# A change to a kernel

A Trainium2 kernel in raw Bass. Each change is traced through the code before it is run; then its result is given, and at the end why.

## The inputs

From the reference program:

~~~python
D_MODEL = 1024
BATCH = 1
SEQ = 1024
DEPTH = 1
FOX_HEADS = 8
FOX_HEAD_DIM = 64
FOX_WIDTH = FOX_HEADS * FOX_HEAD_DIM
Q_BLOCK = 128
RWKV_HEADS = 8
RWKV_HEAD_DIM = 64
RWKV_WIDTH = RWKV_HEADS * RWKV_HEAD_DIM
DECAY_LORA = 64
AAA_LORA = 64
GATE_LORA = 128
LN_X_EPS = 64e-5
N_BRANCHES = 2
SHIFT_WIDTH = 3 * RWKV_WIDTH + DECAY_LORA + AAA_LORA + GATE_LORA
IN_SPLITS = [FOX_WIDTH, 2 * FOX_WIDTH, 3 * FOX_WIDTH, 3 * FOX_WIDTH + FOX_HEADS,
             3 * FOX_WIDTH + FOX_HEADS + SHIFT_WIDTH]
D_IN = 3 * FOX_WIDTH + FOX_HEADS + SHIFT_WIDTH + N_BRANCHES * D_MODEL
RWKV_SPLITS = [RWKV_WIDTH, 2 * RWKV_WIDTH, 3 * RWKV_WIDTH, 3 * RWKV_WIDTH + DECAY_LORA,
               3 * RWKV_WIDTH + DECAY_LORA + AAA_LORA]
N_GROUPS = 4
EXPERTS_PER_GROUP = 8
N_EXPERTS = N_GROUPS * EXPERTS_PER_GROUP
TOP_K = 2
D_EXPERT = 512
MOE_BLOCK = 128
NORM_EPS = 1e-6
kernel_name = 'fox_rwkv7_hmoe_adaln_block'
~~~

The reference program's inputs, by name, type and shape:

~~~text
x: float32 [1, 1024, 1024]
c: float32 [1, 1024]
ada_w: float32 [1, 1024, 6144]
ada_b: float32 [1, 6144]
norm1_g: float32 [1, 1024]
w_in: float32 [1, 1024, 5384]
fox_forget_b: float32 [1, 8]
shift_mu: float32 [1, 1792]
rwkv_w0: float32 [1, 512]
rwkv_w2: float32 [1, 64, 512]
rwkv_a0: float32 [1, 512]
rwkv_a2: float32 [1, 64, 512]
rwkv_g2: float32 [1, 128, 512]
rwkv_k_k: float32 [1, 512]
rwkv_k_a: float32 [1, 512]
rwkv_r_k: float32 [1, 8, 64]
ln_x_g: float32 [1, 512]
ln_x_b: float32 [1, 512]
w_out_fox: float32 [1, 512, 1024]
w_out_rwkv: float32 [1, 512, 1024]
w_o: float32 [1, 1024, 1024]
norm2_g: float32 [1, 1024]
router_group_w: float32 [1, 1024, 4]
router_group_b: float32 [1, 4]
router_expert_w: float32 [1, 1024, 32]
router_expert_b: float32 [1, 32]
exp_w1: float32 [1, 32, 1024, 512]
exp_w3: float32 [1, 32, 1024, 512]
exp_w2: float32 [1, 32, 512, 1024]
final_g: float32 [1024]
~~~

## The kernel

This version passes the check below. Parts that the changes do not touch are left out, as marked.

~~~python
from contextlib import ExitStack
import numpy as np
import concourse.bass as bass
from concourse import mybir
F32 = mybir.dt.float32
F32R = mybir.dt.float32r
I32 = mybir.dt.int32
ALU = mybir.AluOpType
ACT = mybir.ActivationFunctionType
AX = mybir.AxisListType
P = 128
D = 1024
S = 1024
TT = S // P
# ... lines 15 to 18 left out
NC5 = 512
# ... lines 20 to 37 left out
PERIOD = 6
STATIC = 3
BIGS = E // 2 + 1
INNER = (E - STATIC) // PERIOD
INNER_MAX = INNER + 5
# ... lines 43 to 49 left out
class Signals:
# ... lines 51 to 60 left out
    def next_stage(self, stage):
# ... lines 62 to 64 left out
        with self.nc.Block(f"{stage}_cleared") as block:
            @block.gpsimd
            def _(pool):
# ... lines 68 to 72 left out
        self.sig, self.ring = sig, ring
# ... lines 74 to 115 left out
        last = nc.tensor.matmul(out, a_lo, b_hi, start=False, stop=(i == n - 1))
    return last
def front(nc, sig, bank, const, keep, ins, dram, weights):
    h_hi, h_lo, c_silu, mod_bc, ring, w_f = (keep[n] for n in ("h_hi", "h_lo", "c_silu", "mod_bc", "ring", "w_f"))
# ... lines 120 to 125 left out
    with ExitStack() as ctx:
        sb = lambda name, shape, dt=F32: ctx.enter_context(nc.sbuf_tensor(name, shape, dt))
        def over(*specs):
            with ExitStack() as place:
                return [place.enter_context(nc.sbuf_tensor(name, shape, dt)) for name, shape, dt in specs]
# ... lines 131 to 146 left out
        c_col, gb_col, cols, ss, gb_rows = (small[:, int(i):int(j)] for i, j in zip(ends, ends[1:]))
# ... lines 148 to 175 left out
        def _(sp):
# ... lines 177 to 199 left out
        def _(pool):
# ... lines 201 to 207 left out
            pool.dma_start(mod_bc[:, 4, :], ins["norm2_g"].partition_broadcast(P).rearrange("p a n -> p (a n)")).then_inc(sig("g2_in"), 16)
# ... lines 209 to 216 left out
            for m in range(RWKV_TILES + 1):
                if m < RWKV_TILES:
                    i, cols, n = rwkv_part(m)
# ... lines 220 to 223 left out
                    pool.dma_start(shifted[:, m % 2, 0:n], dram["p_rwkv"][i * P:(i + 1) * P, cols]).then_inc(sig(f"prev_in{m % 2}"), 16)
                if m >= 1:
                    i, cols, n = rwkv_part(m - 1)
                    pool.wait_ge(sig("shift_sum"), m)
                    pool.dma_start(dram["p_mix"][i * P:(i + 1) * P, cols], shifted[:, (m - 1) % 2, 0:n]).then_inc(sig(f"mix_out{(m - 1) % 2}"), 16)
# ... lines 229 to 231 left out
        def _(dve):
            link = Link(dve, sig("dve_link_p"))
            tt, stt, ts = nc.vector.tensor_tensor, nc.vector.scalar_tensor_tensor, nc.vector.tensor_scalar
# ... lines 235 to 239 left out
            def shift(m):
                i, cols, n = rwkv_part(m)
# ... lines 242 to 247 left out
                tt(new, new, mu_bc[:, cols], ALU.mult).then_inc(sig("shift_scaled"), 1)
# ... lines 249 to 258 left out
            def mean_square(t):
                dve.wait_ge(sig("x_ss"), t + 1)
                ts(ss[:, t:t + 1], ss[:, t:t + 1], 1.0 / D, EPS, ALU.mult, ALU.add).then_inc(sig("x_ms"), 1)
# ... lines 262 to 264 left out
            def low(n):
                k, half = n % KT, n // KT
                dve.wait_ge(sig("h_hi"), n + 1)
                if by_dve(n):
                    ts(full[:, 2 * (n // 2 % 2), :], flip_bank(n), cols[:, KT + k:KT + k + 1], cols[:, k:k + 1], ALU.mult, ALU.add).then_inc(sig("h_full0"), 1)
# ... lines 270 to 299 left out
            tt(cols, bank[0][:, 0:2 * KT], gb_col[:, 0:2 * KT], ALU.add).then_inc(sig("cols_biased"), 1)
            dve.wait_ge(sig("cols_biased"), 1)
            tt(cols, bank[0][:, 2 * KT:4 * KT], cols, ALU.add).then_inc(sig("cols_sum"), 1)
            dve.wait_ge(sig("cols_sum"), 1)
            stt(out=cols[:, KT:2 * KT], in0=cols[:, KT:2 * KT], scalar=1.0, in1=gb_col[:, 2 * KT:3 * KT], op0=ALU.add, op1=ALU.mult).then_inc(sig("cols_ready"), 1)
# ... lines 305 to 334 left out
            for j in range(len(proj)):
                kind, num, _ = proj[j]
# ... lines 337 to 364 left out
        def _(act):
            def high(j):
# ... lines 367 to 371 left out
                nc.scalar.activation(w_of(w_hi, j)[:, :, 0:n], ring[:, i % 2, :, 0:n], ACT.Copy).then_inc(sig("w_hi"), 1)
            def square(t):
# ... lines 374 to 376 left out
                nc.scalar.activation(sq[:], x_in[:, t, :], ACT.Square, accum_out=ss[:, t:t + 1]).then_inc(sig("x_ss"), 1)
            def features(n):
                k, half = n % KT, n // KT
                act.wait_ge(sig("x_flipped"), n + 1)
                nc.scalar.activation(h_hi[:, k, half * NC5:(half + 1) * NC5], flip_bank(n), ACT.Identity,
                                     scale=cols[:, KT + k:KT + k + 1], bias=cols[:, k:k + 1]).then_inc(sig("h_hi"), 1)
                if not by_dve(n):
                    if n >= 4:
                        act.wait_ge(sig("h_lo"), n - 3)
                    nc.scalar.activation(full[:, 2 * (n // 2 % 2) + 1, :], flip_bank(n), ACT.Identity,
                                         scale=cols[:, KT + k:KT + k + 1], bias=cols[:, k:k + 1]).then_inc(sig("h_full1"), 1)
# ... lines 388 to 394 left out
            nc.scalar.activation(wf_r[:, 0], w_f[:], ACT.Copy).then_inc(sig("wf_hi"), 1)
# ... lines 396 to 398 left out
            for piece in range(KT // 2):
                ks = slice(2 * piece, 2 * piece + 2)
                nc.scalar.activation(w_hi[0][:, ks, :], ring[:, weights.turn["q", 0] % 2, ks, :], ACT.Copy).then_inc(sig("w0_hi"), 1)
# ... lines 402 to 405 left out
            def forget(half):
# ... lines 407 to 413 left out
                nc.scalar.activation(f_abs, f_abs, ACT.Exp, scale=-1.0).then_inc(sig("f_exp"), 1)
                act.wait_ge(sig("f_exp"), half + 1)
                nc.scalar.activation(f_abs, f_abs, ACT.Ln, bias=1.0).then_inc(sig("f_ln"), 1)
                if half:
                    act.wait_ge(sig("ncum"), 2)
                    nc.scalar.activation(f_work[0:H].bitcast(F32R), ncum[:], ACT.Copy).then_inc(sig("ncum_hi"), 1)
# ... lines 420 to 424 left out
            for j, (kind, num, src) in enumerate(proj):
                n = src.shape[2]
                if j == SUM_BEFORE:
                    for i in range(8):
                        act.wait_ge(sig("bc_full"), i + 1)
                        nc.scalar.activation(mod_dst(4 + i), bc_bank(i), ACT.Copy).then_inc(sig("bc_evac"), 1)
                for i in range(8):
# ... lines 432 to 434 left out
                    if kind in ("q", "k"):
# ... lines 436 to 439 left out
                        nc.scalar.activation(stage_r[:, fill % 3, 0, :], ps, ACT.Copy, scale=HD ** -0.5 if kind == "q" else 1.0).then_inc(sig("proj_evac"), 1)
# ... lines 441 to 444 left out
                    else:
# ... lines 446 to 453 left out
                        nc.scalar.activation(stage[:, b, 0:n], ps[:, 0:n], ACT.Sigmoid if kind == "gate" else ACT.Copy).then_inc(sig("proj_evac"), 1)
# ... lines 455 to 470 left out
        def _(pe):
# ... lines 472 to 495 left out
                    last = nc.tensor.transpose(flip_bank(n)[:, t * P:(t + 1) * P], x_in[:, half * HALF + t, k * P:(k + 1) * P], const["ident"][:])
# ... lines 497 to 519 left out
            nc.tensor.transpose(bank[7][:, 0:3 * KT], gb_rows, const["ident"][0:3 * KT, 0:3 * KT]).then_inc(sig("gb_flipped"), 1)
# ... lines 521 to 566 left out
def attend(nc, sig, bank, const, keep, ins, dram, ready, qk_even):
    psum = const["psum"]
# ... lines 569 to 573 left out
    with ExitStack() as ctx:
# ... lines 575 to 601 left out
        def _(sp):
# ... lines 603 to 630 left out
        def _(pool):
# ... lines 632 to 638 left out
        def _(pe):
# ... lines 640 to 670 left out
                        last = nc.tensor.transpose(bank[4 + part][:, i * P:(i + 1) * P], probs[:, e, n % 2, k * P:(k + 1) * P], const["ident"][:])
# ... lines 672 to 699 left out
        def _(act):
            def exponent(e):
                def piece(n):
# ... lines 703 to 707 left out
                    nc.scalar.activation(probs[:, e, n % 2, 0:width(n)], scores(e)[:, 0:width(n)], ACT.Exp,
                                         bias=neg_max[:, e, n:n + 1], accum_out=row_sum[:, e, n:n + 1]).then_inc(sig(f"probs{e}"), 1)
                return piece
            def evacuate(e, part):
                def piece(n):
# ... lines 713 to 718 left out
                    nc.scalar.activation(probs_t[:, e, n % 2, lo:lo + m], bank[4 + part][:, 0:m], ACT.Copy).then_inc(sig(f"probs_t{e}{part}"), 1)
                return piece
            act.wait_ge(sig("att_const"), 2)
            nc.scalar.activation(causal_r[:], causal[:], ACT.Copy).then_inc(sig("mask_r"), 1)
            nc.scalar.activation(ident_r[:], const["ident"][:], ACT.Copy).then_inc(sig("mask_r"), 1)
# ... lines 724 to 730 left out
        def _(dve):
# ... lines 732 to 795 left out
        b.update(w_route=sb("w_route", [P, KT, G + E]), b_route=sb("b_route", [P, G + E]), logits_t=sb("logits_t", [G + E, S]), ms=sb("ow_ms", [P, TT]))
# ... lines 797 to 851 left out
def recur(nc, sig, bank, const, keep, ins, ready, raw, dram, tm_fm, w_out_hi, w_out_lo, late):
    ident, psum = const["ident"], const["psum"]
    PAIRS = H // 2
    with ExitStack() as ctx:
# ... lines 856 to 906 left out
        def slot(h):
# ... lines 908 to 927 left out
        def _(sp):
# ... lines 929 to 1033 left out
        def _(pool):
# ... lines 1035 to 1073 left out
        def _(act):
            def copy(out, ps, name):
                nc.scalar.activation(out, ps, ACT.Copy).then_inc(sig(name), 1)
            def lora_in(t):
# ... lines 1078 to 1083 left out
                nc.scalar.activation(lora[:, P:2 * P], c[:, P:2 * P], ACT.Tanh, scale=0.5).then_inc(sig("lora"), 1)
# ... lines 1085 to 1089 left out
            def decay_tanh(t):
                act.wait_ge(sig("z_biased"), t + 1)
                nc.scalar.activation(sw[:], sw[:], ACT.Tanh, scale=0.5).then_inc(sig("z_tanh"), 1)
            def rate_tanh(t):
                act.wait_ge(sig("a_biased"), t + 1)
                nc.scalar.activation(aa[:], aa[:], ACT.Tanh, scale=0.5).then_inc(sig("a_tanh"), 1)
            def decay_in(t):
# ... lines 1097 to 1099 left out
                nc.scalar.activation(p_in[:], bank[4], ACT.Exp, scale=-EXPM05).then_inc(sig("p_in"), 1)
            def decay_inverse(t):
# ... lines 1102 to 1104 left out
                nc.scalar.activation(p_inv[:], bank[4], ACT.Exp, scale=EXPM05).then_inc(sig("p_inv"), 1)
            def decay_before(t):
# ... lines 1107 to 1109 left out
                nc.scalar.activation(p_ex[:], bank[5], ACT.Exp, scale=-EXPM05).then_inc(sig("p_ex"), 1)
            def chunk_decay(t):
# ... lines 1112 to 1114 left out
                nc.scalar.activation(p_end[:, t % 4, :], bank[4][:, 0:H], ACT.Exp, scale=-EXPM05).then_inc(sig("p_end"), 1)
# ... lines 1116 to 1127 left out
            def key_squares(t):
# ... lines 1129 to 1131 left out
                nc.scalar.activation(sq_k[:], kk[:], ACT.Square).then_inc(sig("kk_sq"), 1)
            def y_squares(t):
# ... lines 1134 to 1136 left out
                nc.scalar.activation(sq_y[:], y[:, t % 2, :], ACT.Square).then_inc(sig("y_sq"), 1)
            def expand(kind):
                def piece(t):
# ... lines 1140 to 1146 left out
                    for b in range(CHUNK // BS):
                        nc.scalar.activation(into[:, :, b * BS:(b + 1) * BS], compact[:, kind], ACT.Copy,
                                             scale=block_mask[:, b:b + 1]).then_inc(sig(f"expanded{kind}"), 1)
# ... lines 1150 to 1262 left out
        def _(pe):
            mm = nc.tensor.matmul
# ... lines 1265 to 1272 left out
            def logits(t):
# ... lines 1274 to 1276 left out
                mm(bank[5], lora_t[0:LORA, 0:P], lora_w[0:LORA, :], start=True, stop=True).then_inc(sig("z_full"), 1)
                mm(bank[4], lora_t[LORA:2 * LORA, 0:P], lora_w[LORA:2 * LORA, :], start=True, stop=True).then_inc(sig("a_full"), 1)
# ... lines 1279 to 1335 left out
            def gates(t):
                pe.wait_ge(sig("gram"), 4 * (t + 1))
                mm(bank[4], lora_t[:, P:2 * P], gate_w[:], start=True, stop=True).then_inc(sig("g_full"), 1)
# ... lines 1339 to 1430 left out
            def branches(t):
                pe.wait_ge(sig("o_fox_lo"), t + 1)
                pe.wait_ge(sig("o_rwkv_lo"), t + 1)
                for half in range(2):
                    cols = slice(half * NC5, (half + 1) * NC5)
# ... lines 1436 to 1501 left out
        def _(dve):
            link = Link(dve, sig("dve_link_r"))
            tt, stt, ts = nc.vector.tensor_tensor, nc.vector.scalar_tensor_tensor, nc.vector.tensor_scalar
            def mark(ins, name, count):
                ins.then_inc(sig(name), 1)
                dve.wait_ge(sig(name), count)
# ... lines 1508 to 1512 left out
            def unit_keys(t):
                r, k, _ = rkv(t)
# ... lines 1515 to 1536 left out
            def rates(t):
                r, k, _ = rkv(t)
# ... lines 1539 to 1541 left out
            def rated_keys(t):
                r, k, _ = rkv(t)
                link(stt(out=kp[:], in0=kp[:], scalar=1.0, in1=k, op0=ALU.add, op1=ALU.mult))
                link(tt(aa[:], aa[:], kk[:], ALU.mult))
            def vectors(i):
                def piece(t):
                    r, k, _ = rkv(t)
# ... lines 1549 to 1551 left out
                    if i == 0:
                        dve.wait_ge(sig("p_ex"), t + 1)
                        stt(out=out, in0=kk[:], scalar=-1.0, in1=p_ex[:], op0=ALU.mult, op1=ALU.mult).then_inc(sig("tm"), 1)
# ... lines 1555 to 1561 left out
            def bonuses(t):
                r, k, _ = rkv(t)
# ... lines 1564 to 1621 left out
            def gate_both(t):
                dve.wait_ge(sig(f"gates_in{t % 2}"), 16 * (t // 2 + 1))
                for half in range(2):
                    cols = slice(half * NC5, (half + 1) * NC5)
# ... lines 1626 to 1629 left out
                    tt(m, bank[4 + 2 * half], g[:, cols], ALU.mult).then_inc(sig("fox_gated"), 1)
# ... lines 1631 to 1676 left out
def load_rows(sp, sig, raw, first, src):
    src = src.rearrange("(k p) n -> p k n", p=P)
    for k in range(0, src.shape[1], 2):
        sp.dma_start(raw[:, first + k:first + k + 2, :], src[:, k:k + 2, :]).then_inc(sig(f"raw_in{(first + k) // 2}"), 16)
def outward(nc, sig, bank, const, keep, ins, dram, late, w_o_hi):
    ident, psum = const["ident"], const["psum"]
    mod_bc, logits = keep["mod_bc"], keep["logits"]
    GE = G + E
    with ExitStack() as ctx:
        x_in, x_mid, h_mid, squares, h_t = (late[n] for n in ("ow_x", "ow_x_mid", "ow_h_mid", "ow_squares", "ow_h_t"))
        w_route, b_route, logits_t, ms = (late[n] for n in ("w_route", "b_route", "logits_t", "ms"))
# ... lines 1688 to 1692 left out
        def _(sp):
            for t in range(TT):
                if t >= 2:
                    sp.wait_ge(sig("x_mid"), t - 1)
# ... lines 1697 to 1703 left out
        def _(pool):
            for t in range(TT):
                pool.wait_ge(sig("ow_ms"), t + 1)
                nc.gpsimd.tensor_tensor(ms[:, t:t + 1], ms[:, t:t + 1], const["neghalf"][:, 0:1], ALU.pow).then_inc(sig("ow_rstd"), 1)
                pool.dma_start(dram["x_mid"][t * P:(t + 1) * P, :], x_mid[:, t % 2, :]).then_inc(sig(f"x_mid_out{t % 2}"), 16)
# ... lines 1709 to 1720 left out
        def _(pe):
# ... lines 1722 to 1756 left out
            def turn_logits(t):
                pe.wait_ge(sig("logits_t"), t + 1)
                nc.tensor.transpose(bank[7][:, t * GE:(t + 1) * GE], logits_t[:, t * P:(t + 1) * P], ident[0:GE, 0:GE]).then_inc(sig("logits_flipped"), 1)
# ... lines 1760 to 1770 left out
        def _(act):
            def copy(out, src, name):
                nc.scalar.activation(out, src, ACT.Copy).then_inc(sig(name), 1)
# ... lines 1774 to 1779 left out
            for s in range(TT + 1):
# ... lines 1781 to 1785 left out
                if s < TT:
                    act.wait_ge(sig("x_mid"), s + 1)
                    if s >= 1:
                        act.wait_ge(sig("h_ss"), s)
                    nc.scalar.activation(squares[:], x_mid[:, s % 2, :], ACT.Square, accum_out=ms[:, s:s + 1]).then_inc(sig("h_ss"), 1)
# ... lines 1791 to 1794 left out
        def _(dve):
            tt, stt, ts = nc.vector.tensor_tensor, nc.vector.scalar_tensor_tensor, nc.vector.tensor_scalar
# ... lines 1797 to 1799 left out
            def residual(t):
# ... lines 1801 to 1807 left out
                tt(xm, w_o_banks(t), mod_bc[:, 0, :], ALU.mult).then_inc(sig("w_o_read"), 1)
                dve.wait_ge(sig("w_o_read"), t + 1)
                tt(xm, xm, x_in[:, t % 2, :], ALU.add).then_inc(sig("x_mid"), 1)
                dve.wait_ge(sig("h_ss"), t + 1)
                ts(ms[:, t:t + 1], ms[:, t:t + 1], 1.0 / D, EPS, ALU.mult, ALU.add).then_inc(sig("ow_ms"), 1)
                dve.wait_ge(sig("ow_rstd"), t + 1)
                stt(out=by_turn(hm), in0=by_row(xm), scalar=ms[:, t:t + 1], in1=by_row(mod_bc[:, 2, :]), op0=ALU.mult, op1=ALU.mult).then_inc(sig("h_scaled"), 1)
                dve.wait_ge(sig("h_scaled"), t + 1)
                tt(by_turn(hm), by_turn(hm), by_row(mod_bc[:, 1, :]), ALU.add).then_inc(sig("h_mid"), 1)
# ... lines 1817 to 1828 left out
def routing(nc, sig, bank, const, keep, dram):
    logits, dest, pair_w = keep["logits"], keep["dest"], keep["pair_w"]
    psum = const["psum"]
    BIG = 1024.0
    with ExitStack() as ctx:
        sb = lambda name, shape, dt=F32: ctx.enter_context(nc.sbuf_tensor(name, shape, dt))
        ones = sb("rt_ones", [P, P])
        before = sb("rt_before", [P, P])
# ... lines 1837 to 1893 left out
    def route_pool(pool):
        link = Link(pool, sig("pool_link_t"))
        count = lambda ap, pattern, base=0, cm=0: link(nc.gpsimd.iota(ap, pattern, base=base, channel_multiplier=cm, allow_small_or_imprecise_dtypes=True))
# ... lines 1897 to 1908 left out
        for e in range(STATIC):
            link(nc.gpsimd.memset(size_bias[:, e:e + 1], float(E * S << STATIC - e)))
# ... lines 1911 to 1913 left out
        count(steps[:], [[MAIN, S // MAIN]])
        count(rounds[:], [[PERIOD, PERIOD]])
        count(own[:, 0:1], [[1, 1]], 0, 1)
        count(own[:, 1:2], [[1, 1]], -E, 1)
# ... lines 1918 to 1921 left out
        count(iota_r[:], [[1, MAIN]])
        count(iota_u[:], [[1, UNITS_ALL]])
        count(pair[:], [[S, 2], [P, TT]], 1, 1)
# ... lines 1925 to 1930 left out
        for par in range(2):
            link(nc.gpsimd.tensor_copy(idx[:, 0, par:par + 1], keep["row_token"][:, par:par + 1]))
            nc.gpsimd.tensor_tensor(keep["ex_spare"][:], const["neghalf"][:, 0:1], const["neghalf"][:, 0:1], ALU.mult)
            pool.indirect_dma_start(x_in[:, par, :], None, dram["h_mid"], bass.IndirectOffsetOnAxis(ap=idx[:, 0, par:par + 1], axis=0),
                                    bounds_check=S - 1, oob_is_err=False).then_inc(sig(f"x_in_e{par}"), 16)
    def route_act(act):
        act.wait_ge(sig("rt_gshift"), 1)
        nc.scalar.activation(gexp[:], gexp[:], ACT.Exp).then_inc(sig("rt_gexp"), 1)
# ... lines 1939 to 1949 stand in the diff
                last = nc.tensor.matmul(bank[2][0:UNITS_ALL, 0:MAIN], of_unit[:, j, t, :], of_row[:, j, t, :],
                                        start=(j == 0 and t == 0), stop=(j == 1 and t == TT - 1))
        last.then_inc(sig("by_unit_full"), 1)
        pe.wait_ge(sig("by_unit"), 1)
        pick = const["ident"][0:UNITS_ALL]
        for i in range(P // REST):
            nc.tensor.matmul(bank[4][i * REST:(i + 1) * REST, 0:E], by_unit[:, 0:REST], pick[:, 1:UNITS_BASE:2], start=True, stop=True)
        for i in range(P // MAIN):
            rows = slice(i * MAIN, (i + 1) * MAIN)
            nc.tensor.matmul(bank[3][rows, 0:E], by_unit[:], pick[:, 0:UNITS_BASE:2], start=True, stop=True)
            last = nc.tensor.matmul(bank[3][rows, E:BLOCKS], by_unit[:], pick[:, UNITS_BASE:UNITS_BASE + BLOCKS - E], start=True, stop=True)
# ... lines 1961 to 1966 stand in the diff
        gl = logits[:, :, 0:G]
        def first_hot(out, vals, top, iota, low, n):
            link(tt(out, vals, bt(top, n), ALU.is_equal))
            dve.wait_ge(sig("rt_counts"), 1)
            link(stt(out=out, in0=out, scalar=-BIG, in1=be(iota, n), op0=ALU.mult, op1=ALU.add))
            link(red(idx[:], out, AX.X, ALU.min))
            link(tt(out, be(low, n), bt(idx[:], n), ALU.is_equal))
# ... lines 1974 to 1981 left out
        link(stt(out=el[:], in0=hot[:, 0], scalar=2.0 * NEG, in1=el[:], op0=ALU.mult, op1=ALU.add))
# ... lines 1983 to 1991 left out
        link(nc.vector.reciprocal(pair_w[:, :, 0], gsum[:]))
        tt(pair_w[:, :, 1], pair_w[:, :, 0], best[:, 1, :], ALU.mult).then_inc(sig("pair_w"), 1)
# ... lines 1994 to 1998 left out
        link(stt(out=size[:], in0=total, scalar=float(E), in1=size_bias[:], op0=ALU.mult, op1=ALU.add))
# ... lines 2000 to 2002 left out
        link(stt(out=column[:], in0=order[:], scalar=2.0, in1=column_bias[:], op0=ALU.mult, op1=ALU.add))
        link(stt(out=column[:], in0=is_small[:], scalar=float(STATIC - E), in1=column[:], op0=ALU.mult, op1=ALU.add))
# ... lines 2005 to 2012 left out
        link(stt(out=diff[:], in0=column[:], scalar=float(P), in1=over_row[:], op0=ALU.mult, op1=ALU.subtract))
# ... lines 2014 to 2044 left out
        link(stt(out=taken[:], in0=token_f[:], scalar=0.0, in1=free_row[:], op0=ALU.is_equal, op1=ALU.mult))
        link(stt(out=token_f[:], in0=token_f[:], scalar=1.0, in1=taken[:], op0=ALU.subtract, op1=ALU.add))
# ... lines 2047 to 2062 left out
        rows_out(half_f, 2.0, own[:, 2:3], keep["row_half"])
        rows_out(rest_f, 4.0, own[:, 3:4], keep["row_quarter"])
# ... lines 2065 to 2073 left out
def experts(nc, sig, bank, const, keep, ins, dram, out):
    psum, ident = const["psum"], const["ident"]
# ... lines 2076 to 2078 left out
    D4 = D // 4
    x_in, idx, spare, x_t, sig_m, sig_r = (keep[n] for n in ("ex_x", "ex_idx", "ex_spare", "ex_x_t", "ex_sig_m", "ex_sig_r"))
    route_pool, route_act, route_pe, route_dve = routing(nc, sig, bank, const, keep, dram)
    with ExitStack() as ctx:
        sb = lambda name, shape, dt=F32: ctx.enter_context(nc.sbuf_tensor(name, shape, dt))
        hid_m = sb("ex_hid_m", [P, FH])
        hid_r = sb("ex_hid_r", [P, P])
        hid_t = sb("ex_hid_t", [P, FH + P])
        y = sb("ex_y", [P, 2, NC5])
        y_rest = sb("ex_y_rest", [P, D4])
# ... lines 2089 to 2094 stand in the diff
        firsts = w13[:, 0].rearrange("p j k n -> p (j k n)").rearrange("p (t n) -> p t n", t=TT)
# ... lines 2096 to 2102 stand in the diff
                return c // per * times + more
            return i * (PERIOD // per * times) + (c // per * times + more)
        def near(blk, by):
            return blk[0], blk[1] + by
        def big(blk):
            return blk[1] % 2 == 0 or first_blocks(blk, 2)
        def rest_number(blk, times=1, more=0):
            if first_blocks(blk, 2):
                return blk[1] * times + more
            return number(blk, 2, times, times + more)
        def first_blocks(blk, n):
            return blk[0] is None and blk[1] < n
        def slots(eng, slot):
            for n in range(STATIC):
                slot((None, n), (None, n - 1) if n else None, (None, n + 1))
            eng.wait_ge(sig("blocks"), 1)
            inner = eng.value_load(blocks[0:1, 0:1], min_val=INNER, max_val=INNER_MAX)
            with eng.Fori(0, inner) as i:
                for c in range(STATIC, STATIC + PERIOD):
                    slot((i, c), (i, c - 1), (i, c + 1))
            for c in range(STATIC, PERIOD + 2):
                slot((inner, c), (inner, c - 1), (inner, c + 1) if c < PERIOD + 1 else None)
            return inner
        @block.sync
        def _(sp):
# ... lines 2128 to 2130 left out
            def next_up(blk):
                e = expert_of(blk)
                sp.wait_ge(sig("x_flipped"), number(near(blk, -BUFS), 1, 1, 2))
                up_weights(blk, e)
            def next_down(blk):
                e = expert_of(blk)
                sp.wait_ge(sig("hid_flipped"), number(near(blk, -BUFS), 1, 1, 2))
                load_down(sp, sig, keep, ins, blk[1] % BUFS, e)
            def expert_of(blk):
                at = number(blk, 1, 1, 1)
                place = blocks[0:1, at:at + 1] if isinstance(at, int) else blocks[0:1, bass.ds(at, 1)]
                return sp.value_load(place, min_val=0, max_val=E - 1)
            for n in range(STATIC):
                if n == STATIC - 1:
                    for par in range(2):
                        sp.wait_ge(sig(f"x_in_e{par}"), 16)
# ... lines 2147 to 2149 left out
            inner = sp.value_load(blocks[0:1, 0:1], min_val=INNER, max_val=INNER_MAX)
            e = expert_of((None, STATIC))
            sp.wait_ge(sig("first_gate"), 1)
            load_up(sp, sig, keep, ins, 0, 0, e)
            sp.wait_ge(sig("rest_done"), 1)
            load_up(sp, sig, keep, ins, 0, 1, e)
            with sp.Fori(0, inner) as i:
# ... lines 2157 to 2166 stand in the diff
            sp.wait_ge(sig("y_rest_out"), rest_number(near(end, -1), 16, 16))
            sp.dma_start(mod_bc[:, 4, :], ins["final_g"].rearrange("(a n) -> a n", a=1).partition_broadcast(P).rearrange("p a n -> p (a n)")).then_inc(sig("fg_in"), 16)
            for q in range(2):
                sp.wait_ge(sig(f"y_out{q}"), number(end, 2, 16, 16))
            for t in range(TT):
# ... lines 2172 to 2181 stand in the diff
        def _(pool):
            def index(kind, table, blk, name, count):
                at, par = number(blk), blk[1] % 2
                src = table[:, at:at + 1] if isinstance(at, int) else table[:, bass.ds(at, 1)]
                nc.gpsimd.tensor_copy(idx[:, kind, par:par + 1], src).then_inc(sig(name), 1)
                pool.wait_ge(sig(name), count)
                nc.gpsimd.tensor_tensor(spare[:], const["neghalf"][:, 0:1], const["neghalf"][:, 0:1], ALU.mult)
                return bass.IndirectOffsetOnAxis(ap=idx[:, kind, par:par + 1], axis=0)
            def gather(blk):
                par = blk[1] % 2
                pool.wait_ge(sig("x_flipped"), number(blk, 1, 1, -1))
                at = index(0, keep["row_token"], blk, "idx_in", number(blk, 1, 1, -1))
                pool.indirect_dma_start(x_in[:, par, :], None, dram["h_mid"], at, bounds_check=S - 1,
# ... lines 2195 to 2207 stand in the diff
                if ahead:
                    gather(near(blk, 2))
                if before:
                    store(before)
                if not behind:
                    store(blk)
            route_pool(pool)
            for n in range(STATIC):
                if n == 1:
                    pool.wait_ge(sig("rows_out"), 2)
                slot((None, n), (None, n - 1) if n else None, (None, n + 1))
            pool.wait_ge(sig("blocks"), 1)
            inner = pool.value_load(blocks[0:1, 0:1], min_val=INNER, max_val=INNER_MAX)
            with pool.Fori(0, inner) as i:
                for c in range(STATIC, STATIC + PERIOD):
                    slot((i, c), (i, c - 1), (i, c + 1))
            for c in range(STATIC, PERIOD + 2):
                slot((inner, c), (inner, c - 1), (inner, c + 1) if c < PERIOD + 1 else None, c < PERIOD)
            end = (inner, PERIOD + 1)
# ... lines 2227 to 2239 stand in the diff
            def flip_x(blk):
                pe.wait_ge(sig(f"x_in_e{blk[1] % 2}"), number(blk, 2, 16, 16))
                for k in range(KT):
                    last = nc.tensor.transpose(psum[:, k * P:(k + 1) * P], x_in[:, blk[1] % 2, k * P:(k + 1) * P], ident[:])
                last.then_inc(sig("x_flipped"), 1)
            def up_main(blk):
                b, ps = blk[1] % BUFS, bank[2 + blk[1] % 2]
                if not first_blocks(blk, 2):
                    pe.wait_ge(sig("hidden_m"), number(blk, 1, 1, -1))
                for j in range(2):
                    pe.wait_ge(sig(f"w{1 + 2 * j}_in{b}"), number(blk, 3, 16, 16))
                    for k in range(KT):
                        for h in range(2):
                            last = mm(ps[h * MAIN:(h + 1) * MAIN, j * FH:(j + 1) * FH], x_t[:, k, 0:MAIN], w13[:, b, j, k, h * FH:(h + 1) * FH],
                                      start=(k == 0), stop=(k == KT - 1))
                    if j == 0 and first_blocks(blk, 1):
                        rest_of(0, 0).then_inc(sig("first_gate"), 1)
                last.then_inc(sig("main_done"), 1)
            def rest_of(b, j):
                if j == 0:
                    pe.wait_ge(sig("blocks"), 1)
                for k in range(KT):
                    for r in range(FK):
                        h, c = r // 2, r % 2
                        last = mm(bank[5][r * REST:(r + 1) * REST, j * P:(j + 1) * P], x_t[:, k, MAIN:MAIN + REST],
                                  w13[:, b, j, k, h * FH + c:(h + 1) * FH:2], start=(k == 0), stop=(k == KT - 1))
                return last
            def up_rest(blk):
                b = blk[1] % BUFS
                if first_blocks(blk, 1):
                    rest_of(0, 1).then_inc(sig("rest_done"), 1)
                    return
                pe.wait_ge(sig("hidden_r"), rest_number(blk))
                for k in range(KT):
                    for r in range(FK):
                        h, c = r // 2, r % 2
                        last = mm(bank[5][r * REST:(r + 1) * REST, 0:2 * P].rearrange("p (j n) -> p j n", j=2), x_t[:, k, MAIN:MAIN + REST],
                                  w13[:, b, :, k, h * FH + c:(h + 1) * FH:2], start=(k == 0), stop=(k == KT - 1))
                last.then_inc(sig("rest_done"), 1)
            def down(blk, main_bank=6):
                b = blk[1] % BUFS
                pe.wait_ge(sig("hid_t"), number(blk, 1, 1, 1))
                pe.wait_ge(sig(f"w2_in{b}"), number(blk, 3, 16, 16))
                if not first_blocks(blk, 1):
                    pe.wait_ge(sig("y_main"), number(blk))
                for k in range(FK):
                    for half in range(2):
                        last = mm(bank[main_bank][half * MAIN:(half + 1) * MAIN, :], hid_tm[:, k % 2, k // 2, :],
                                  w2[b][:, k, half * NC5:(half + 1) * NC5], start=(k == 0), stop=(k == FK - 1))
                last.then_inc(sig("main_down"), 1)
                if big(blk):
                    if not first_blocks(blk, 1):
                        pe.wait_ge(sig("y_rest"), rest_number(blk))
                    for k in range(FK):
                        for r in range(4):
                            last = mm(bank[7][r * REST:(r + 1) * REST, 0:D4], hid_tr[:, k, :], w2[b][:, k, r * D4:(r + 1) * D4],
                                      start=(k == 0), stop=(k == FK - 1))
                    last.then_inc(sig("rest_down"), 1)
# ... lines 2298 to 2310 stand in the diff
                    last = nc.tensor.transpose(bank[4][:, c * P:(c + 1) * P], hid_m[:, c * P:(c + 1) * P], ident[:])
                if big(blk):
                    pe.wait_ge(sig("hidden_r"), rest_number(blk, 1, 1))
                    last = nc.tensor.transpose(bank[4][:, FH:FH + P], hid_r[:], ident[:])
                last.then_inc(sig("hid_flipped"), 1)
# ... lines 2316 to 2322 stand in the diff
                return nc.scalar.activation(out, src, ACT.Copy)
            def x_copy(blk):
                act.wait_ge(sig("x_flipped"), number(blk, 1, 1, 1))
                rows = MAIN + REST if big(blk) else MAIN
                copy(x_t[:, :, 0:rows], psum[:, 0:D].rearrange("p (k t) -> p k t", k=KT)[:, :, 0:rows]).then_inc(sig("x_t"), 1)
            def slot(blk, before, behind):
                if not before:
                    x_copy(blk)
                act.wait_ge(sig("main_done"), number(blk, 1, 1, 1))
                nc.scalar.activation(sig_m[:], bank[2 + blk[1] % 2][:, 0:FH], ACT.Sigmoid).then_inc(sig("sig_m"), 1)
                if big(blk):
                    act.wait_ge(sig("rest_done"), rest_number(blk, 1, 1))
                    nc.scalar.activation(sig_r[:], bank[5][:, 0:P], ACT.Sigmoid).then_inc(sig("sig_r"), 1)
                if behind:
                    x_copy(behind)
            route_act(act)
            for h in range(2):
                rows = slice(h * MAIN, (h + 1) * MAIN)
                copy(gate_m[rows, :], mod_bc[rows, 3, h * NC5:(h + 1) * NC5]).then_inc(sig("gate_rows"), 1)
# ... lines 2342 to 2357 stand in the diff
                dve.wait_ge(sig(f"sig_{kind}"), count)
                nc.vector.tensor_tensor(sigm[:], ps[:, 0:n], sigm[:], ALU.mult).then_inc(sig(f"silu_{kind}"), 1)
                dve.wait_ge(sig(f"silu_{kind}"), count)
                nc.vector.tensor_tensor(hidden[:].rearrange("p (c q) -> p q c", c=q), ps[:, n:2 * n].rearrange("p (q c) -> p q c", c=q),
                                        sigm[:].rearrange("p (q c) -> p q c", c=q), ALU.mult).then_inc(sig(f"hidden_{kind}"), 1)
            def move_y(blk, main_bank=6):
                dve.wait_ge(sig("main_down"), number(blk, 1, 1, 1))
# ... lines 2365 to 2381 stand in the diff
                if not behind:
                    move_y(blk, 0)
            route_dve(dve)
            dve.wait_ge(sig("gate_rows"), 6)
            slots(dve, slot)
            tt, stt, ts = nc.vector.tensor_tensor, nc.vector.scalar_tensor_tensor, nc.vector.tensor_scalar
            dve.wait_ge(sig("cb_x_in"), 16)
            dve.wait_ge(sig("fg_in"), 16)
# ... lines 2390 to 2410 stand in the diff
        def _(pool):
            nc.gpsimd.memset(const["ident"][:], 0.0).then_inc(sig("const_set"), 1)
            nc.gpsimd.memset(const["ones"][:], 1.0).then_inc(sig("const_set"), 1)
            nc.gpsimd.memset(const["neghalf"][:], -0.5).then_inc(sig("const_set"), 1)
            pool.wait_ge(sig("const_set"), 1)
            nc.gpsimd.affine_select(out=const["ident"][:], in_=const["ident"][:], compare_op=ALU.not_equal, fill=1.0,
                                    base=0, pattern=[[-1, P]], channel_multiplier=1).then_inc(sig("const_set"), 1)
            pool.wait_ge(sig("const_set"), 4)
def build(nc, ins, out):
    dram = {
        "p_rwkv": nc.dram_tensor("p_rwkv", (S + 1, SHIFT), F32, kind="Internal").ap(),
        "p_mix": nc.dram_tensor("p_mix", (S, SHIFT), F32, kind="Internal").ap(),
        "qk": nc.dram_tensor("qk", (2, 2, W, S), F32, kind="Internal").ap(),
        "v": nc.dram_tensor("v", (S, W), F32, kind="Internal").ap(),
        "ncum": nc.dram_tensor("ncum", (H, 2, S), F32, kind="Internal").ap(),
        "blocks_u": nc.dram_tensor("blocks_u", (H, P // BS * BLOCK_PITCH), F32, kind="Internal").ap(),
        "blocks_x": nc.dram_tensor("blocks_x", (2 * UNITS * BS * BS,), F32, kind="Internal").ap(),
        "o_fox_t": nc.dram_tensor("o_fox_t", (W, S), F32, kind="Internal").ap(),
        "o_rwkv": nc.dram_tensor("o_rwkv", (S, W), F32, kind="Internal").ap(),
        "gates": nc.dram_tensor("gates", (S, 2 * D), F32, kind="Internal").ap(),
        "x_mid": nc.dram_tensor("x_mid", (S, D), F32, kind="Internal").ap(),
        "h_mid": nc.dram_tensor("h_mid", (S, D), F32, kind="Internal").ap(),
        "pair_rows": nc.dram_tensor("pair_rows", (2 * S, D), F32, kind="Internal").ap(),
    }
    with ExitStack() as ctx:
        sig = Signals(nc, ctx)
        psum = ctx.enter_context(nc.psum_tensor("psum", [P, 8 * NC5], F32))
        bank = [psum[:, i * NC5:(i + 1) * NC5] for i in range(8)]
        sb = lambda name, shape, dt=F32: ctx.enter_context(nc.sbuf_tensor(name, shape, dt))
        const = {"ident": sb("ident", [P, P]), "ones": sb("ones", [P, P]), "neghalf": sb("neghalf", [P, H]), "psum": psum}
        keep = {"mod_bc": sb("mod_bc", [P, 5, D])}
# ... lines 2442 to 2520 left out
~~~

## The check

Each version is built for the chip and then run in the instruction-level simulator with its race detector on. The run must end, and the outputs must be finite and agree with the reference within bounds. A version can fail by a data race, a semaphore race, a deadlock, NaN or inf, wrong values, a read of memory that it has not written, or a refusal by the build. The simulator fills memory that was never written with NaN and refuses most reads of bytes that still belong to an earlier tile.

## Change 1, to the kernel above

~~~diff
--- before.py
+++ after.py
@@ -1939,11 +1939,15 @@
         act.wait_ge(sig("rt_ratio"), 1)
         nc.scalar.activation(best[:, 1, :], best[:, 1, :], ACT.Exp).then_inc(sig("rt_ratio_exp"), 1)
     def route_pe(pe):
+        def idle_products(n):
+            for _ in range(n):
+                nc.tensor.matmul(bank[7], const["ident"][:], keep["mod_bc"][:, 3, 0:NC5], start=True, stop=True)
         pe.wait_ge(sig("rt_const"), 1)
         pe.wait_ge(sig("rt_both"), 1)
         all_tiles = both[:].rearrange("p t e -> p (t e)")
         nc.tensor.matmul(bank[0][:, 0:TT * E], before[:], all_tiles, start=True, stop=True).then_inc(sig("ranks"), 1)
         nc.tensor.matmul(bank[1][:, 0:TT * E].rearrange("p (e t) -> p e t", t=TT), ones[:], both[:].rearrange("p t e -> p e t"), start=True, stop=True).then_inc(sig("totals"), 1)
+        idle_products(9)
         for j in range(2):
             pe.wait_ge(sig("of_place"), 2 * (j + 1))
             for t in range(TT):
@@ -1961,6 +1965,7 @@
         last.then_inc(sig("pairs_flipped"), 1)
         pe.wait_ge(sig("held"), 1)
         nc.tensor.matmul(bank[5][0:1, 0:BLOCKS], held[0:BLOCKS, 0:1], const["ident"][0:BLOCKS, 0:BLOCKS], start=True, stop=True).then_inc(sig("table_flipped"), 1)
+        idle_products(4)
     def route_dve(dve):
         link = Link(dve, sig("dve_link_t"))
         tt, stt, ts, red = nc.vector.tensor_tensor, nc.vector.scalar_tensor_tensor, nc.vector.tensor_scalar, nc.vector.tensor_reduce
@@ -2089,6 +2094,7 @@
         ms = sb("cb_ms", [P, TT])
         mod_bc, pair_w = keep["mod_bc"], keep["pair_w"]
         gate_m, gate_r = mod_bc[:, 0, 0:NC5], mod_bc[:, 0, NC5:NC5 + D4]
+        spread = mod_bc[:, 1, :].rearrange("p (j t q) -> p j t q", j=2, t=TT // 2)
         hid_tm = hid_t[:, 0:FH].rearrange("p (c h t) -> p c h t", c=2, h=2)
         hid_tr = hid_t[:, FH:FH + P].rearrange("p (k t) -> p k t", k=FK)
         x_mid = w13[:, 2].rearrange("p j k n -> p (j k n)").rearrange("p (t n) -> p t n", t=TT)
@@ -2096,7 +2102,11 @@
         seconds = w13[:, 1].rearrange("p j k n -> p (j k n)").rearrange("p (t n) -> p t n", t=TT)
         squares = x_in[:, 0, :]
         block = ctx.enter_context(nc.Block("experts"))
-        LATE = (TT - 2, TT - 1)
+        def by_pe(t):
+            return t % 2 == 0
+        def cb_sum(t):
+            first = (t + 2) % 8
+            return psum[:, first * NC5:(first + 2) * NC5]
         def number(blk, per=1, times=1, more=0):
             i, c = blk
             if i is None:
@@ -2157,10 +2167,12 @@
                 for c in range(STATIC, STATIC + PERIOD):
                     next_up((i, c + 1))
                     next_down((i, c))
-            for c in range(STATIC, PERIOD + 2):
-                if c < PERIOD + 1:
-                    next_up((inner, c + 1))
+            for c in range(STATIC, PERIOD):
+                next_up((inner, c + 1))
                 next_down((inner, c))
+            next_down((inner, PERIOD))
+            next_up((inner, PERIOD + 1))
+            next_down((inner, PERIOD + 1))
             end = (inner, PERIOD + 1)
             sp.wait_ge(sig("main_done"), number(end, 1, 1, -1))
             sp.dma_start(x_mid, dram["x_mid"].rearrange("(t p) n -> p t n", p=P)).then_inc(sig("cb_x_in"), 16)
@@ -2172,10 +2184,7 @@
                 sp.dma_start(firsts[:, t, :], dram["pair_rows"][t * P:(t + 1) * P, :]).then_inc(sig(f"cb_rows_in{t}"), 16)
                 sp.dma_start(seconds[:, t, :], dram["pair_rows"][S + t * P:S + (t + 1) * P, :]).then_inc(sig(f"cb_rows_in{t}"), 16)
             for t in range(TT):
-                if t in LATE:
-                    sp.wait_ge(sig("cb_late"), LATE.index(t) + 1)
-                else:
-                    sp.wait_ge(sig("cb_out"), t + 1)
+                sp.wait_ge(sig("cb_out"), t + 1)
                 sp.dma_start(out[0, t * P:(t + 1) * P, :], x_mid[:, t, :]).then_inc(sig("out_done"), 16)
             sp.wait_ge(sig("out_done"), 16 * TT)
         @block.gpsimd
@@ -2195,13 +2204,13 @@
                                         oob_is_err=False).then_inc(sig(f"x_in_e{par}"), 16)
             def store(blk):
                 par = blk[1] % 2
+                at = index(1, keep["row_half"], blk, "idx_main", number(blk, 1, 1, 1))
                 pool.wait_ge(sig("y_main"), number(blk, 1, 1, 1))
-                at = index(1, keep["row_half"], blk, "idx_main", number(blk, 1, 1, 1))
                 pool.indirect_dma_start(dram["pair_rows"].rearrange("r (a n) -> (r a) n", a=2), at, y[:, par, :], None,
                                         bounds_check=4 * S - 1, oob_is_err=False).then_inc(sig(f"y_out{par}"), 16)
                 if big(blk):
+                    at = index(2, keep["row_quarter"], blk, "idx_rest", rest_number(blk, 1, 1))
                     pool.wait_ge(sig("y_rest"), rest_number(blk, 1, 1))
-                    at = index(2, keep["row_quarter"], blk, "idx_rest", rest_number(blk, 1, 1))
                     pool.indirect_dma_start(dram["pair_rows"].rearrange("r (a n) -> (r a) n", a=4), at, y_rest[:], None,
                                             bounds_check=8 * S - 1, oob_is_err=False).then_inc(sig("y_rest_out"), 16)
             def slot(blk, before, behind, ahead=True):
@@ -2227,13 +2236,9 @@
             for q in range(2):
                 pool.wait_ge(sig(f"y_out{q}"), number(end, 2, 16, 16))
             pool.wait_ge(sig("y_rest_out"), rest_number(near(end, -1), 16, 16))
-            pool.wait_ge(sig("fg_in"), 16)
             for t in range(TT):
                 pool.wait_ge(sig("cb_ms"), t + 1)
                 nc.gpsimd.tensor_tensor(ms[:, t:t + 1], ms[:, t:t + 1], const["neghalf"][:, 0:1], ALU.pow).then_inc(sig("cb_rstd"), 1)
-                if t >= 1 and t - 1 not in LATE:
-                    pool.wait_ge(sig("cb_normal"), t)
-                    nc.gpsimd.tensor_tensor(x_mid[:, t - 1, :], x_mid[:, t - 1, :], mod_bc[:, 4, :], ALU.mult).then_inc(sig("cb_out"), 1)
         @block.tensor
         def _(pe):
             mm = nc.tensor.matmul
@@ -2298,13 +2303,15 @@
             def slot(blk, before, behind):
                 if not before:
                     flip_x(blk)
+                if not behind:
+                    down(before)
                 pe.wait_ge(sig("x_t"), number(blk, 1, 1, 1))
                 up_main(blk)
                 if big(blk):
                     up_rest(blk)
                 if behind:
                     flip_x(behind)
-                if before:
+                if before and behind:
                     down(before)
                 pe.wait_ge(sig("hidden_m"), number(blk, 1, 1, 1))
                 for c in range(2):
@@ -2316,7 +2323,22 @@
                 if not behind:
                     down(blk, 0)
             route_pe(pe)
-            slots(pe, slot)
+            end = (slots(pe, slot), PERIOD + 1)
+            pe.wait_ge(sig("spread"), TT)
+            pe.wait_ge(sig("cb_x_in"), 16)
+            halves = [slice(h * NC5, (h + 1) * NC5) for h in range(2)]
+            for t in range(0, TT, 2):
+                if t == TT // 2:
+                    pe.wait_ge(sig("y_rest"), rest_number(near(end, -1), 1, 1))
+                    pe.wait_ge(sig("y_main"), number(end, 1, 1, 1))
+                for cols in halves:
+                    mm(cb_sum(t)[:, cols], ident[:], x_mid[:, t, cols], start=True, stop=False)
+            for t in range(0, TT, 2):
+                pe.wait_ge(sig(f"cb_rows_in{t}"), 32)
+                for cols in halves:
+                    mm(cb_sum(t)[:, cols], spread[:, 0, t // 2, :], firsts[:, t, cols], start=False, stop=False)
+                    last = mm(cb_sum(t)[:, cols], spread[:, 1, t // 2, :], seconds[:, t, cols], start=False, stop=True)
+                last.then_inc(sig("cb_sum"), 1)
         @block.scalar
         def _(act):
             def copy(out, src):
@@ -2342,16 +2364,19 @@
             for i in range(4):
                 rows = slice(i * REST, (i + 1) * REST)
                 copy(gate_r[rows, :], mod_bc[rows, 3, i * D4:(i + 1) * D4]).then_inc(sig("gate_rows"), 1)
+            act.wait_ge(sig("pair_w"), 1)
+            for j in range(2):
+                for t in range(0, TT, 2):
+                    nc.scalar.activation(spread[:, j, t // 2, :], ident[:], ACT.Copy, scale=pair_w[:, t, j:j + 1]).then_inc(sig("spread"), 1)
             slots(act, slot)
-            for t in range(TT + 1):
-                if t < TT:
-                    act.wait_ge(sig("cb_x"), t + 1)
-                    if t >= 1:
-                        act.wait_ge(sig("cb_ss"), t)
-                    nc.scalar.activation(squares, x_mid[:, t, :], ACT.Square, accum_out=ms[:, t:t + 1]).then_inc(sig("cb_ss"), 1)
-                if t >= 1 and t - 1 not in LATE:
-                    act.wait_ge(sig("cb_rstd"), t)
-                    nc.scalar.activation(x_mid[:, t - 1, :], x_mid[:, t - 1, :], ACT.Copy, scale=ms[:, t - 1:t]).then_inc(sig("cb_normal"), 1)
+            for t in range(TT):
+                if by_pe(t):
+                    act.wait_ge(sig("cb_sum"), t // 2 + 1)
+                else:
+                    act.wait_ge(sig("cb_x"), t // 2 + 1)
+                if t >= 1:
+                    act.wait_ge(sig("cb_ss"), t)
+                nc.scalar.activation(squares, cb_sum(t) if by_pe(t) else x_mid[:, t, :], ACT.Square, accum_out=ms[:, t:t + 1]).then_inc(sig("cb_ss"), 1)
         @block.vector
         def _(dve):
             def silu(blk, kind, sigm, ps, n, hidden, q, count):
@@ -2365,17 +2390,22 @@
                 if not first_blocks(blk, 2):
                     dve.wait_ge(sig(f"y_out{blk[1] % 2}"), number(blk, 2, 16))
                 nc.vector.tensor_tensor(y[:, blk[1] % 2, :], bank[main_bank], gate_m, ALU.mult).then_inc(sig("y_main"), 1)
+            def move_rest(blk):
+                dve.wait_ge(sig("rest_down"), rest_number(blk, 1, 1))
+                if not first_blocks(blk, 1):
+                    dve.wait_ge(sig("y_rest_out"), rest_number(blk, 16))
+                nc.vector.tensor_tensor(y_rest[:], bank[7][:, 0:D4], gate_r, ALU.mult).then_inc(sig("y_rest"), 1)
             def slot(blk, before, behind):
+                if not behind:
+                    move_y(before)
+                    move_rest(before)
                 silu(blk, "m", sig_m, bank[2 + blk[1] % 2], FH, hid_m, 2, number(blk, 1, 1, 1))
                 if big(blk):
                     silu(blk, "r", sig_r, bank[5], P, hid_r, 1, rest_number(blk, 1, 1))
-                if before:
+                if before and behind:
                     move_y(before)
-                if before and big(before):
-                    dve.wait_ge(sig("rest_down"), rest_number(before, 1, 1))
-                    if not first_blocks(before, 1):
-                        dve.wait_ge(sig("y_rest_out"), rest_number(before, 16))
-                    nc.vector.tensor_tensor(y_rest[:], bank[7][:, 0:D4], gate_r, ALU.mult).then_inc(sig("y_rest"), 1)
+                    if big(before):
+                        move_rest(before)
                 dve.wait_ge(sig("hid_flipped"), number(blk, 1, 1, 1))
                 n = FH + P if big(blk) else FH
                 nc.vector.tensor_copy(hid_t[:, 0:n], bank[4][:, 0:n]).then_inc(sig("hid_t"), 1)
@@ -2390,21 +2420,23 @@
             def combined(t):
                 dve.wait_ge(sig(f"cb_rows_in{t}"), 32)
                 stt(out=x_mid[:, t, :], in0=firsts[:, t, :], scalar=pair_w[:, t, 0:1], in1=x_mid[:, t, :], op0=ALU.mult, op1=ALU.add).then_inc(sig("cb_first"), 1)
-                dve.wait_ge(sig("cb_first"), t + 1)
+                dve.wait_ge(sig("cb_first"), t // 2 + 1)
                 stt(out=x_mid[:, t, :], in0=seconds[:, t, :], scalar=pair_w[:, t, 1:2], in1=x_mid[:, t, :], op0=ALU.mult, op1=ALU.add).then_inc(sig("cb_x"), 1)
             def mean_square(t):
                 dve.wait_ge(sig("cb_ss"), t + 1)
                 ts(ms[:, t:t + 1], ms[:, t:t + 1], 1.0 / D, EPS, ALU.mult, ALU.add).then_inc(sig("cb_ms"), 1)
             def final(t):
                 dve.wait_ge(sig("cb_rstd"), t + 1)
-                stt(out=x_mid[:, t, :], in0=x_mid[:, t, :], scalar=ms[:, t:t + 1], in1=mod_bc[:, 4, :], op0=ALU.mult, op1=ALU.mult).then_inc(sig("cb_late"), 1)
-            for t in range(TT):
-                combined(t)
-                if t >= 1:
-                    mean_square(t - 1)
-            final(LATE[0])
-            mean_square(TT - 1)
-            final(LATE[1])
+                stt(out=x_mid[:, t, :], in0=cb_sum(t) if by_pe(t) else x_mid[:, t, :], scalar=ms[:, t:t + 1], in1=mod_bc[:, 4, :],
+                    op0=ALU.mult, op1=ALU.mult).then_inc(sig("cb_out"), 1)
+            for t in range(0, TT, 2):
+                combined(t + 1)
+                mean_square(t)
+                if t >= 2:
+                    final(t - 1)
+                final(t)
+                mean_square(t + 1)
+            final(TT - 1)
 def constants(nc, sig, const):
     with nc.Block("constants") as block:
         @block.gpsimd
~~~

### Trace

1. Hunks in order.
- `route_pe`: 9 and 4 idle matmuls into bank 7, reading `ident` and `mod_bc[:, 3, 0:NC5]`.
- `spread` is a view of `mod_bc[:, 1]`, [128, 2, 4, 128].
- `LATE` goes; `by_pe` and `cb_sum` come (bank pairs).
- SP: the last `next_up`/`next_down` calls are reordered, and output waits only on `cb_out`.
- Pool: `index` moves before the `y_main`/`y_rest` waits; the combine keeps only the power.
- PE: `down(before)` goes first in the last slot; a combine by matmul follows.
- ACT: 8 `spread` writes; squares read PSUM for even t.
- DVE: `move_rest`, a reordered last slot, and a new combine order.

2. Idle matmuls. Could bank 7 be in use? `route_pe` is fully printed and uses banks 0, 1, 2, 4, 3 and 5. Bank 7 is next written by `down`, also on PE, with `start=(k == 0)`. The Trainium skill's PSUM page says matmuls start and complete in program order, and a first matmul clears the bits in its quadrants, so leftovers do not add. In experts slice 3 of `mod_bc` is otherwise only read, by the printed ACT `copy(gate_m ...)` and `copy(gate_r ...)` lines. One [128, 512] fp32 output fills exactly one bank.

3. `spread`. Its size is 2·4·128 = 1024, one slice. Slice 1 was last read by `outward`, an earlier stage. In experts, the printed code uses slices 0, 3 and 4. ACT waits on `pair_w` 1, which is incremented on the column-1 write, after the linked reciprocal wrote column 0. There are 2·4 = 8 increments, and PE waits on `TT` = 8. Could ACT block DVE here? `pair_w` comes from `route_dve`, while the six `gate_rows` increments precede this wait, so DVE does not depend on it in a circle.

4. SP order at the tail. Now up 4, down 3, up 5, down 4, up 6, down 5, down 6, up 7, down 7. `next_down` of 6 waits on `hid_flipped` at number(3)+2, so block 4 is flipped; PE ran `down(3)` before those transposes, and w2[0] is free. `next_up` of 7 waits for `x_flipped` of block 5, which PE issues in slot 4 after `up_main(4)` and `up_rest(4)`. Neither wait needs a load that SP has yet to issue.

5. The last slot, block 7, with before = 6. PE: `down(6)` needs `hid_t` of 6 (end of DVE slot 6), `y_main` through 5 (DVE slot 6) and `y_rest` through 4 (DVE slot 5). Then come `up_main(7)`, the hidden wait, the transposes and `down(7, 0)`. DVE: `move_y(6)`, `move_rest(6)`, then silu of 7. The DVE waits need `main_down` and `rest_down`, now issued by PE before `up_main(7)`. `y_out0` for block 4 and `y_rest_out` for 4 come from Pool slot 5. There is no cycle. `behind` is None only in this slot, and 6 is even, so the unconditional `move_rest` matches `big`.

6. Pool stores. Can `index` overwrite `idx[:, 1, par]` while the indirect DMA of block n−2 still uses it? Previously `y_main` of n implied `y_out` of n−2, because `move_y` waits on it. Now the copy comes first, and Pool has seen only `y_main` of n−1, which implies `y_out` of n−3. For kind 2, blocks 2, 4 and 6 all use par 0, and `y_rest` used to imply the former `y_rest_out`. So completion of the older DMA is no longer awaited.

7. What reads the indices? `indirect_dma_start` is issued on Pool. The Trainium skill's DMA page says such descriptors are computed by the GPSIMD cores, and the SDMA engines then consume descriptors. On that account, the index column is consumed at generation, not during the transfer. Do the cores finish generating before the overwrite? Between store n−2 and index n lies index n−1, with `pool.wait_ge(sig(name), count)` on its copy. That copy completes only when all eight cores are done, and each core takes instructions in order, so generation for n−2, main and rest, is over. The chip-level hazard closes there. Whether the detector charges the index read to the transfer until its semaphore is not shown by any printed line; this stays a residual risk. The data operands `y` and `y_rest` are still guarded by the moved waits, so values are safe.

8. PE combine, banks. `cb_sum`: t=0 banks 2,3; t=2 banks 4,5; t=4 banks 6,7; t=6 banks 0,1.
- Banks 2,3: the last readers are ACT `sig_m` and DVE silu; PE waited on `hidden_m` of 7, which follows `sig_m`.
- Bank 4: the `hid_t` copy, awaited by `down(7, 0)`.
- Bank 5: block 6's `hidden_r` was awaited in slot 6; block 7 is not big.
- Banks 6,7 and 0: guarded at t == 4 by `y_rest` (inner·3 + 5) and `y_main` (inner·6 + 8), the full totals.
- Bank 1: the `x_t` copy of 7 was awaited before `up_main(7)`.

9. PE combine, values. The identity product starts each bank with `x_mid`. Then diag(pair_w[:, t, 0]) times `firsts` and the second product accumulate with `start=False`; no other start hits those banks between. Each output is 512 columns. Are the operands all fp32? `w13` is filled from SP without a cast and `ident` is fp32. `cb_x_in` 16 covers `x_mid`, and `cb_rows_in{t}` 32 covers both row DMAs. Could a stray NaN in one row spread over partitions? Every token's two pair rows are stored before loading, so rows are finite on the printed path.

10. Combine counts. DVE runs `combined` of 1, 3, 5, 7, with `cb_first` expected at 1, 2, 3, 4 by `t // 2 + 1`. ACT at odd t uses the same formula on `cb_x`, and at even t on `cb_sum`. At t=0 DVE does combined(1), mean_square(0), final(0), mean_square(1). At t=2: combined(3), mean_square(2), final(1), final(2), mean_square(3). At t=6: combined(7), mean_square(6), final(5), final(6), mean_square(7), then final(7). Finals are in order 0 to 7, so SP's `cb_out` t+1 names the right tile. ACT's t-th square needs only `cb_sum` or `cb_x` already due, so nothing circles.

11. Hazards in `final`. Even t reads one PSUM input and writes `x_mid[:, t]`; PE's read of that tile precedes `cb_sum`, then `cb_ss`, `cb_ms` and `cb_rstd`. ACT finished the banks at `cb_ss`, while other tiles use other banks. Odd t writes after ACT's read, by the same chain. `mod_bc[:, 4]` is now read by DVE alone, which waits on `fg_in`, so the wait Pool dropped is unneeded. `squares` in `x_in[:, 0]`: ACT's first write follows `cb_sum`, hence PE's last flip; later writes follow `cb_ss`.

12. Weighing. Every count, bank and buffer closes on printed lines except the index column's overwrite, which rests on the indices being read at descriptor generation. If the detector holds them for the transfer, that would be a data race, met within the first rewritten slots. A pass is the likelier forecast; the riskiest access is the `tensor_copy` into `idx`, closed by the `idx_main`/`idx_rest` waits between generations.

Verdict before the run: it passes the check (chance of passing: 68 in 100).

### Result

The version failed with a data race.

~~~text
RaceCondition: Single-core race (core 0)
WRITE(ex_idx) without proper synchronization with prior op READ(ex_idx) that updates y_out0 to 32, but this WRITE only waited on y_out0 >= 16.
Prior Instruction I-14029 :  PL DMACopy out=[dt.float32@pair_rows_set:[[512, 4096], [1, 512]]] in=[dt.float32@ex_y_set:[[1024, 128], [1, 512]], dt.int32@ex_idx_set+2:[[6, 128], [1, 1]], R[Pool_val_4095_14027]] queue=qPoolDynamic mode=Copy oob_is_err=False cce_op=AluOpType.bypass single_packet=False ant_dge_precooked=False  update:S[y_out0]+=16
Current Instruction I-14080 :  PL TensorCopy out=[dt.int32@ex_idx_set+2:[[6, 128], [1, 1]]] in=[dt.int32@row_half_set:R[Pool_tmp_14083][[64, 128], [1, 1]]]  update:S[stage_24]++1
~~~

## Trying a fix

Step 6 found it: `ex_idx_set+2` is `idx[:, 1, 0]`, `y_out0` 32 is block 2's store, and block 4's `index` had only 16 awaited. Step 7's generation argument fails the check. Waits on the older `y_out` and, for kind 2, `y_rest_out` keep `index` ahead of `y_main` and `y_rest`.

~~~diff
--- before.py
+++ after.py
@@ -2205,4 +2205,6 @@
             def store(blk):
                 par = blk[1] % 2
+                if not first_blocks(blk, 2):
+                    pool.wait_ge(sig(f"y_out{par}"), number(blk, 2, 16))
                 at = index(1, keep["row_half"], blk, "idx_main", number(blk, 1, 1, 1))
                 pool.wait_ge(sig("y_main"), number(blk, 1, 1, 1))
@@ -2210,4 +2212,6 @@
                                         bounds_check=4 * S - 1, oob_is_err=False).then_inc(sig(f"y_out{par}"), 16)
                 if big(blk):
+                    if not first_blocks(blk, 2):
+                        pool.wait_ge(sig("y_rest_out"), rest_number(blk, 16))
                     at = index(2, keep["row_quarter"], blk, "idx_rest", rest_number(blk, 1, 1))
                     pool.wait_ge(sig("y_rest"), rest_number(blk, 1, 1))
~~~

Block 4 now waits for `y_out0` at 32 and block 2's rest store for `y_rest_out` at 32, the totals of all earlier stores. Each counted DMA was already issued by Pool, and the next increment follows the wait, so neither a deadlock nor a semaphore race arises. The counts match those in `move_y` and `move_rest`. The remaining risk is a fault in the last slot or the combine, which the failed run never reached; their banks and counts close on the printed lines. Chance of passing: 85 in 100.

The patched version passed the check.

The run confirms that both added waits satisfy the check and that the last slot and combine, which the failed run never reached, pass too; the patched version was not run on a chip. It cures the fault and keeps `index` ahead of the `y_main` and `y_rest` waits. It gives up starting the copy before the older store lands. Block 2's rest copy also awaits block 1's store, which used the other `idx` column. No run tested the kind 2 hunk alone.

## Why change 1 failed

The check counts the index column as read by the indirect DMA until that DMA's completion semaphore arrives; the message lists the column among the `DMACopy` inputs. Before the change, the `y_main` wait stood ahead of `index` and covered this, since block 4's `move_y` first awaits block 2's store.

Chip harm is unclear (not run): neither the printed code nor the message fixes when the Q7 cores last read the index list.

The trace in hindsight. Steps 6 and 7 reached the exact place. Step 6 rightly found that "completion of the older DMA is no longer awaited". Step 7 then closed it with "the index column is consumed at generation, not during the transfer". Which cores compute descriptors does not settle when an offset operand may be overwritten.

The wait on index n−1's copy orders the Pool cores' instructions, but it is no wait on a DMA completion. The DMA page names the completion semaphore as the ordering an author has. The code showed the rest: the indirect DMA takes `at`, an access to `idx[:, kind, par:par + 1]`, and increments only `y_out{par}`, and no wait that Pool had passed before the next write, directly or through another engine, covered that increment.

Step 12 carried this as a residual risk and still forecast a pass.

Kind 2 had lost the same kind of wait: of `y_rest`, block 4's copy followed only 3, which gives `y_rest_out` 32, while block 2's DMA makes it 48. The message does not name that pair. The patched version waits for 48.

To carry over. When a wait is moved past the write of an indirect DMA's index buffer, check that a wait, directly or through another engine, or an explicit Pool drain still orders the write after the completion of the last DMA that used that column; the check treats the index as read until then.
